# A change to a kernel

A Trainium2 kernel in Tile. Each change is traced through the code before it is run; then its result is given, and at the end why.

## The inputs

From the reference program:

~~~python
D_MODEL = 1024
BATCH = 1
SEQ = 256
DEPTH = 1
PLE_DIM = 256
D_FF = 2816
MLA_HEADS = 8
MLA_NOPE = 64
MLA_ROPE = 32
MLA_QK = MLA_NOPE + MLA_ROPE
MLA_V = 64
MLA_Q_RANK = 256
MLA_KV_RANK = 128
ROPE_THETA = 10000.0
DIFF_HEADS = 4
DIFF_QK = 64
DIFF_V = 2 * DIFF_QK
MIX_WIDTH = MLA_HEADS * MLA_V + DIFF_HEADS * DIFF_V
IN_SIZES = (MLA_Q_RANK, MLA_KV_RANK, MLA_ROPE,
            DIFF_HEADS * 2 * DIFF_QK, DIFF_HEADS * 2 * DIFF_QK, DIFF_HEADS * DIFF_V)
N_IN = sum(IN_SIZES)
IN_OFFSETS = [int(v) for v in np.cumsum(IN_SIZES)[:-1]]
Q_BLOCK = 128
EPS = 1e-6
DEPTH_2 = 2
N_EVEN = (DEPTH_2 + 1) // 2
N_ODD = DEPTH_2 // 2
HG_HEADS = 4
HG_DK = 128
HG_DV = 128
HG_WIDTH = HG_HEADS * HG_DK
HG_CHUNK = 32
CV_CH = D_MODEL - HG_HEADS * HG_DV
CV_K = 31
IN_COLS = 4 * HG_WIDTH + 2 * CV_CH
POOL_WINDOWS = (2, 4, 8, 16)
POOL_GROUPS = len(POOL_WINDOWS)
POOL_CH = D_MODEL // POOL_GROUPS
MEM_LEN = 256
XA_HEADS = 4
XA_DH = D_MODEL // XA_HEADS
LN_EPS = 1e-5
RMS_EPS = 1e-6
def setup_inputs(seed=0):
    out = dict(first_inputs(seed))
    for name, value in second_inputs(seed + 1).items():
        if name != "x":
            out[name + "_2"] = value
    return out
def setup_inputs(seed=0):
    import zlib
    import numpy as np
    out = dict(_drawn_inputs(seed))
    spreads = {}
    factors = {'g_ffn1': 5.415,
     'g_mix': 3.133,
     'g_q_lat': 8.0,
     'g_kv_lat': 8.0,
     'g_mla_q': 8.0,
     'g_mla_k': 8.0,
     'g_diff_q': 6.005,
     'g_diff_k': 6.309,
     'g_diff_sub': 5.774,
     'g_ffn2': 7.943,
     'g_ple_in': 8.0,
     'b_ple_gate': 8.0,
     'g_ple_out': 6.263,
     'lb_param_2': 6.795,
     'mem_ln_g_2': 8.0,
     'mem_ln_b_2': 5.492,
     'hg_norm_g_2': 8.0,
     'cv_b_2': 64.0,
     'cv_ln_g_2': 64.0,
     'cv_ln_b_2': 64.0,
     'pool_scale_2': 8.0}
    for name, (base, spread) in spreads.items():
        noise = np.random.default_rng([zlib.crc32(name.encode()), seed]).standard_normal(out[name].shape)
        drawn = base * np.exp(spread * noise) if base else spread * noise
        out[name] = __import__('jax').numpy.asarray(drawn.astype(out[name].dtype))
    for name, factor in factors.items():
        out[name] = (out[name] * factor).astype(out[name].dtype)
    return out
~~~

## The kernel

This version passes the check below. Parts that the changes do not touch are left out, as marked.

~~~python
import math
from collections import deque
import numpy as np
import concourse.bass as bass
import concourse.tile as tile
from concourse import mybir
F32 = mybir.dt.float32
F32R = mybir.dt.float32r
U32 = mybir.dt.uint32
AF = mybir.ActivationFunctionType
ALU = mybir.AluOpType
AX = mybir.AxisListType
P = 128
T = 256
D = 1024
NB = D // P
DFF = 2816
NF = DFF // P
RMS_EPS = 1e-6
LN_EPS = 1e-5
ALPHA = 4.0 ** 0.25
LAM_INIT = 0.2
LOOK_HI = 3
# ... lines 24 to 30 stand in the diff
    return np.asarray(a).reshape(-1, P).T
def rows(a):
    v = np.asarray(a).reshape(1, -1)
    return np.broadcast_to(v, (P, v.shape[1]))
# ... lines 35 to 57 left out
VEC_COLS = dict(g_ffn1=8, g_mix=8, g_ffn2=8, g_ple_in=8, b_ple_gate=8, g_ple_out=8, g_q_lat=2,
                g_kv_lat=1, g_diff_sub=1, hg_norm_g_2=4, cv_b_2=4, cv_ln_g_2=4, cv_ln_b_2=4,
                pool_scale_2=8, mem_ln_g_2=8, mem_ln_b_2=8, ln_mix_g_2=16, ln_mix_b_2=16,
                ln_xa_g_2=16, ln_xa_b_2=16, ln_ffn_g_2=16, ln_ffn_b_2=16, lb_param_2=12,
# ... lines 62 to 71 left out
    same = (i[:, None] // 32) == (i[None, :] // 32)
# ... lines 73 to 86 left out
    bias = np.stack([-(2.0 ** (-8.0 * (h + 1) / 4)) * dist for h in range(4)])
# ... lines 88 to 103 left out
NULL = Null()
class Net:
    def __init__(self, tc=None, aps=None, order=None, dbg=None):
        self.dry = tc is None
        self.order = [] if self.dry else order
        self.packers = {}
        self.pos = 0
        self.prepped = 0
        self.rested = 0
        self.delayed = []
        self.half = {}
        self.loaded = 0
        self.ready = {}
        self.raws = {}
        self.bg = deque()
        self.dbg = dbg
        if self.dry:
            self.nc = self.tc = NULL
            self.aps = {k: NULL for k in ("xT", "pT", "memT", "vec", "const", "bias", "wts", "out")}
            self.pe = self.ve = self.ac = self.po = NULL
        else:
            self.tc, self.nc, self.aps = tc, tc.nc, aps
            self.pe, self.ve, self.ac, self.po = (
                tc.nc.tensor, tc.nc.vector, tc.nc.scalar, tc.nc.gpsimd)
            self.chunks = chunks_of(order)
            self.chunk_of = {}
# ... lines 130 to 137 stand in the diff
        return NULL if self.dry else self.pst.tile([P, w], F32, name=name, tag="st%d" % w, bufs=ST_BUFS[w])
    def ps(self, name):
        return NULL if self.dry else self.pps.tile([P, 512], F32, name=name, tag="ps", bufs=8)
    def vec(self, name, c=0, n=1):
        a = VEC_AT[name] + c
        return self.vt[:, a:a + n]
    def get(self, name, u, width):
        if self.bg:
            try:
                next(self.bg[0])
            except StopIteration:
                self.bg.popleft()
        if self.dry:
            self.order.append((name, u, width))
            return NULL, NULL
        p = self.pos
        assert self.order[p] == (name, u, width), (self.order[p], name, u)
        while self.prepped < min(p + 1 + LOOK_HI, len(self.order)):
            self.prep_hi(self.prepped)
            self.prepped += 1
        while self.rested < min(p + 1 + LOOK_LO, len(self.order)):
            self.prep_lo(self.rested)
            self.rested += 1
        self.pos += 1
        self.tick()
        return self.ready.pop(p)
    def later(self, *fns):
        if self.dry:
            for f in fns:
                f()
# ... lines 168 to 174 stand in the diff
        while self.delayed:
            self.tick()
    def prep_hi(self, i):
        c = self.chunk_of[i]
        while self.loaded < min(c + RAW_BUFS, len(self.chunks)):
            n = self.loaded
            units, at, width = self.chunks[n]
            raw = self.praw.tile([P, 2048], F32, name="raw", tag="raw", bufs=RAW_BUFS)
            src = self.aps["wts"][at:at + P * width].rearrange("(p c) -> p c", p=P)
            self.nc.sync.dma_start(out=raw[:, :width], in_=src)
            self.raws[n] = raw
            self.loaded += 1
        units, _, _ = self.chunks[c]
        off = sum(self.order[j][2] for j in units if j < i)
        w = self.order[i][2]
        raw = self.raws[c][:, off:off + w]
        hi = self.pw.tile([P, 1024], F32R, name="hi", tag="hi", bufs=W_BUFS)
        self.ac.copy(hi[:, :w], raw)
        self.half[i] = (raw, hi)
    def prep_lo(self, i):
        raw, hi = self.half.pop(i)
        w = self.order[i][2]
        lo = self.pw.tile([P, 1024], F32R, name="lo", tag="lo", bufs=W_BUFS)
        self.ve.tensor_tensor(lo[:, :w], raw, hi[:, :w].bitcast(F32), ALU.subtract)
        self.ready[i] = (hi, lo)
    def flush_bg(self):
        while self.bg:
            for _ in self.bg.popleft():
# ... lines 203 to 209 stand in the diff
        seen = set()
        self.packers[name] = lambda inp, u: np.concatenate(
            [src(inp, j, k) for j, k in tiles[8 * u:8 * u + 8]], axis=1)
# ... lines 213 to 231 stand in the diff
    def stream_B(self, name, K, N, kper, src, x, evac, step=None):
        self.packers[name] = lambda inp, u: np.concatenate(
            [src(inp, u * kper + i) for i in range(kper)], axis=1)
        acc = [self.ps("accB"), self.ps("accB")]
        for u in range(K // kper):
            hi, lo = self.get(name, u, kper * N)
            for i in range(kper):
                k = u * kper + i
                xk = x(k) if callable(x) else x[k]
# ... lines 241 to 252 left out
    def split(self, src, gain=None, name="xs"):
        xs = self.Tt(name, F32R)
        self.split_into(xs, src, gain)
        return xs
    def split_later(self, src, name="xs"):
        xs = self.Tt(name, F32R)
        hi = xs[:, :T]
# ... lines 260 to 262 left out
    def split_into(self, xs, src, gain=None):
        hi = xs[:, :T]
# ... lines 265 to 270 left out
    def setup(self):
        nc, po, ve = self.nc, self.po, self.ve
# ... lines 273 to 289 left out
    def stats(self, n, eps, sums):
        return Stats(self, n, eps, sums)
# ... lines 292 to 298 left out
    def debug(self, name, tiles, w=T):
        if self.dbg is not None and not self.dry:
            self.dbg(self, name, tiles, w)
class Stats:
    def __init__(self, net, n, eps, sums):
        self.net, self.n, self.eps, self.sums = net, n, eps, sums
        self.acc = [None, None]
        self.last = [None, None]
        self.k = 0
        self.z = {}
    def add(self, z):
        net = self.net
        sq = net.St("sq")
        net.ac.activation(sq, z, AF.Square)
        self.z[self.k] = z
        for i, v in enumerate((sq, z) if self.sums else (sq,)):
            if self.k == 0:
                self.acc[i] = v
            elif self.k < self.n - 1:
                if self.k == 1:
                    a = net.St("acc%d" % i)
                    net.ve.tensor_tensor(a, self.acc[i], v, ALU.add)
                    self.acc[i] = a
                else:
                    net.ve.tensor_tensor(self.acc[i], self.acc[i], v, ALU.add)
            else:
                self.last[i] = v
        self.k += 1
    def totals(self):
        net = self.net
# ... lines 329 to 340 left out
    def rms(self):
        net = self.net
        tot = self.totals()
        ms = net.st("ms", 2)
        r = net.st("r", 2)
        net.ve.tensor_scalar(ms, tot[:, 0:2], 1.0 / (self.n * P), self.eps, ALU.mult, ALU.add)
        net.po.tensor_tensor(r, ms, net.mhalf[:, :2], ALU.pow)
        return r
    def rms_rows(self, r, *scales):
        net = self.net
        pb = net.ps("pb")
        net.bcast(pb[:, :T], r)
        out = []
        for s in scales:
            rb = net.St("rb")
            net.ac.activation(rb, pb[:, :T], AF.Copy, scale=s)
# ... lines 357 to 362 stand in the diff
        r = net.st("r", 4)
        ve.tensor_scalar(m[:, 0:4], tot[:, 0:4], 1.0 / (self.n * P), None, ALU.mult)
        ve.tensor_tensor(m[:, 4:6], m[:, 2:4], m[:, 2:4], ALU.mult)
        ve.tensor_tensor(m[:, 6:8], m[:, 0:2], m[:, 4:6], ALU.subtract)
# ... lines 367 to 376 stand in the diff
    return w[k * P:(k + 1) * P, j * P:(j + 1) * P]
def row_tiles(nj, K, head=0, korder=None):
    ko = list(korder or range(K))
    t = [(j, k) for k in ko for j in range(head)]
# ... lines 381 to 387 stand in the diff
    for k in range(NB):
        n.nc.sync.dma_start(out=H[k], in_=aps["xT"][:, k * T:(k + 1) * T])
    n.setup()
    def enter(k, h, stat, gain):
        stat.add(h)
        return n.split(h, n.vec(gain, k))
    def ffn(tag, H, xs, stat, wg, wu, wd, after):
        names = (wg, wu)
# ... lines 396 to 406 stand in the diff
                n.later(lambda: ac.activation(s, s, AF.Silu))
                held[j // 2] = s
            else:
# ... lines 410 to 420 stand in the diff
        n.stream_T(tag + "d", row_tiles(NB, NF), lambda inp, j, k: cut(w2(inp, wd), k, j), hd, evac2)
    stat = n.stats(NB, RMS_EPS, False)
    xs = {}
    for k in range(NB):
        xs[k] = enter(k, H[k], stat, "g_ffn1")
    stat2 = n.stats(NB, RMS_EPS, False)
# ... lines 427 to 436 stand in the diff
        h = n.St("h")
        ve.tensor_tensor(h, H[j], o, ALU.add)
        H[j] = h
        x3[j] = enter(j, h, stat3, "g_ffn2")
    n.nc.scalar.preload_act_table_set("silu_and_others")
    n.stream_T("wout", row_tiles(NB, NB, 3, [4, 5, 6, 7, 0, 1, 2, 3]),
               lambda inp, j, k: cut(w2(inp, "w_out"), k, j), yo, evac_out)
    n.debug("h2", [H[k] for k in range(NB)])
    stat4 = n.stats(NB, RMS_EPS, False)
    x4 = {}
    def after2(k, h):
# ... lines 448 to 483 stand in the diff
    return NULL if n.dry else ap.rearrange("p (a b) -> p a b", a=a)
def over(n, ap, b):
    return NULL if n.dry else ap.unsqueeze(2).to_broadcast([P, ap.shape[1], b])
def inv_rms(n, ss, count):
# ... lines 488 to 499 stand in the diff
            c = slice(t * T, (t + 1) * T)
            ve.tensor_tensor_reduce(src[:, c], S[:, c], bias[:, c], 1.0, -3.0e38, ALU.add, ALU.max,
                                    mx[:, t:t + 1])
        ve.tensor_scalar(mx, mx, -1.0, None, ALU.mult)
    E = n.Tt("E")
# ... lines 505 to 511 stand in the diff
def transposed(n, E, name="pt"):
    o = n.ps(name)
    for kb in range(2):
        for t in range(2):
# ... lines 516 to 522 stand in the diff
    for nm in ("rope_q", "rope_k"):
        tab = n.St("rope")
        g = n.vec(nm, 0, 32)
        cs = three(n, n.ct[:, C_CS:C_CS + 128], 2)
        tb = three(n, tab[:, :128], 2)
        if not n.dry:
            po.tensor_tensor(tb[:, :, 0:32], cs[:, :, 0:32], g.unsqueeze(1).to_broadcast([P, 2, 32]), ALU.mult)
            po.tensor_tensor(tb[:, :, 32:48], cs[:, :, 32:48], g[:, 16:32].unsqueeze(1).to_broadcast([P, 2, 16]), ALU.mult)
            po.tensor_tensor(tb[:, :, 48:64], cs[:, :, 48:64], g[:, 0:16].unsqueeze(1).to_broadcast([P, 2, 16]), ALU.mult)
# ... lines 532 to 537 left out
    ac.activation(small[:, 0:2], small[:, 0:2], AF.Exp)
    ve.scalar_tensor_tensor(small[:, 2:3], small[:, 0:1], LAM_INIT, small[:, 1:2], ALU.add, ALU.subtract)
    po.tensor_scalar(small[:, 3:4], n.vec("mla_q"), 96.0 ** -0.5, None, ALU.mult)
    po.tensor_scalar(small[:, 4:5], n.vec("diff_q"), 0.125, None, ALU.mult)
    po.tensor_scalar(small[:, 5:6], n.vec("g_diff_sub"), 1.0 - LAM_INIT, None, ALU.mult)
    bias = []
    for h in range(4):
        b = n.Tt("bias")
        n.nc.gpsimd.dma_start(out=b, in_=n.aps["bias"][h])
# ... lines 547 to 555 stand in the diff
    krot = n.st("krot", 64)
    def evac0(t, o):
        r = rmix()
        for i, (a, b) in enumerate(((0, 256), (256, 384), (384, 416))):
            ac.activation(junk[:, a:b], o[:, a:b], AF.Square, scale=r[:, t:t + 1],
                          accum_out=ss0[:, 2 * i + t:2 * i + t + 1])
# ... lines 562 to 588 left out
    def qk(dst):
        def evac(t, o):
# ... lines 591 to 613 left out
    K = {(t, g): n.Tt("Kn") for t in range(2) for g in range(2)}
    V = {}
    def heads(tl):
        return NULL if n.dry else tl[:, :384].rearrange("p (h d) -> p h d", h=4)
    def nope(dst):
        def evac(t, o):
# ... lines 620 to 650 left out
    def evac_v(dst, scaled):
        def evac(t, o):
            v = n.Tt("v")
            if scaled:
                ac.activation(v, o, AF.Copy, scale=rmix()[:, t:t + 1])
            else:
                ac.copy(v, o)
            dst[t] = v
        return evac
# ... lines 660 to 669 stand in the diff
            o = n.ps("dT")
            for t in range(2):
                pe.transpose(o[:, t * P:(t + 1) * P], src[t][:, h * P:(h + 1) * P], n.ident)
            s = n.St("dT")
            ac.activation(s, o[:, :T], AF.Copy, scale=gain)
            dT[nm, h] = s
    n.stream_B("vd", NB, 512, 2, win(1440, 1952), xm, evac_v(vd, True), step=dtrans)
    mT = {}
    def mtrans(h):
        for nm, src, gain in (("q", Q, small[:96, 3:4]), ("k", K, n.vec("mla_k")[:96])):
            o = n.ps("mT")
            for t in range(2):
                c = (h % 4) * 96
                pe.transpose(o[:96, t * P:(t + 1) * P], src[t, h // 4][:, c:c + 96], n.ident)
            s = n.St("mT")
            ac.activation(s[:96], o[:96, :T], AF.Copy, scale=gain)
            mT[nm, h] = s
    yo = {}
    state = {}
    oD = [n.ps("oD"), n.ps("oD")]
    def diff_s(h):
        parts = []
        for m in range(2):
            S = n.ps("S")
# ... lines 694 to 705 left out
    def pt(h, key):
# ... lines 707 to 720 left out
    def diff_norm():
        for t in range(2):
# ... lines 723 to 727 left out
            u = n.Tt("dn")
            ve.tensor_tensor(three(n, u, 4), three(n, oD[t], 4), over(n, ss, 128), ALU.mult)
            dD[t] = u
    def diff_out(h):
        o = n.ps("oT")
        for t in range(2):
            pe.transpose(o[:, t * P:(t + 1) * P], dD[t][:, h * P:(h + 1) * P], n.ident)
        yo[4 + h] = n.split(o[:, :T], small[:, 5:6], name="yo")
    for i in range(7):
        if i < 4:
            diff_s(i)
        if 0 <= i - 1 < 4:
            mtrans(2 * (i - 1))
# ... lines 741 to 749 stand in the diff
        for t in range(2):
            n.mm(S[:, t * T:(t + 1) * T], mT["q", h][:96, t * P:(t + 1) * P], mT["k", h][:96, :T])
        state["E", h], state["r", h] = softmax_parts(n, S)
    def mla_o(h):
# ... lines 754 to 761 left out
    def mla_half(g):
        for t in range(2):
            u = mD.setdefault(t, n.Tt("mD"))
            for h in range(4 * g, 4 * g + 4):
                ac.activation(u[:, h * 64:(h + 1) * 64], oM[t][:, h * 64:(h + 1) * 64], AF.Copy,
                              scale=state["r", h][:, t:t + 1])
        for b in (2 * g, 2 * g + 1):
            o = n.ps("oT")
            for t in range(2):
                pe.transpose(o[:, t * P:(t + 1) * P], mD[t][:, b * P:(b + 1) * P], n.ident)
            yo[b] = n.split(o[:, :T], name="yo")
    for i in range(8 + 3):
        if i < 8:
            mla_s(i)
        if 0 <= i - 2 < 8:
            pt(i - 2, None)
        if 3 <= i < 7:
            diff_out(i - 3)
        if 0 <= i - 3 < 8:
# ... lines 781 to 786 stand in the diff
    out = {}
    def run():
        st = n.stats(NB, LN_EPS, True)
# ... lines 790 to 802 stand in the diff
    ve, ac = n.ve, n.ac
    t = n.St("nt")
    ve.tensor_tensor(t, z, pb[:, :T], ALU.mult)
    ve.tensor_tensor(t, t, pb[:, T:], ALU.add)
    x = xs_dst = None
    if keep is not None and k in keep:
        x = keep[k]
    else:
        x = n.St("x")
        if keep is not None:
            keep[k] = x
    ac.activation(x, t, AF.Identity, scale=n.vec(g, k), bias=n.vec(b, k))
    if xs is not None:
        xs[k] = n.split(x)
class Lazy:
    def __init__(self, n, st, g, b, off=0, keep=None):
        self.n, self.st, self.g, self.b, self.off = n, st, g, b, off
        self.xs, self.keep, self.pb = {}, {}, None
        if keep:
            self.keep.update(keep)
    def __call__(self, k):
        while k not in self.xs:
            self.make(len(self.xs))
        return self.xs[k]
    def start(self):
        if self.pb is None:
            self.pb = self.st.norm()
    def make(self, k):
        self.start()
        n, ve, ac = self.n, self.n.ve, self.n.ac
        t = n.St("nt")
        ve.tensor_tensor(t, self.st.z[k], self.pb[:, :T], ALU.mult)
        ve.tensor_tensor(t, t, self.pb[:, T:], ALU.add)
        x = self.keep.get(k)
        if x is None:
            x = self.keep[k] = n.St("x")
        g, b = n.vec(self.g, self.off + k), n.vec(self.b, self.off + k)
        ac.activation(x, t, AF.Identity, scale=g, bias=b)
        xs = self.xs[k] = n.Tt("xs", F32R)
        ac.activation(xs[:, :T], t, AF.Identity, scale=g, bias=b)
        ve.tensor_tensor(xs[:, T:], x, xs[:, :T].bitcast(F32), ALU.subtract)
def mem_kv(n, l, mx):
    KT, V = {}, {}
    def run():
        n.packers["xk%d" % l] = lambda inp, u: np.concatenate(
            [cut(w2(inp, "xa_wk_2", l), k, u) for k in range(NB)], axis=1)
        for j in range(NB):
            o = n.ps("kT")[:, :T]
            hi, lo = n.get("xk%d" % l, j, 1024)
# ... lines 852 to 859 left out
        for half in range(2):
# ... lines 861 to 864 left out
            acc = [n.ps("vB"), n.ps("vB")]
            for u in range(4):
                hi, lo = n.get(nm, u, 1024)
                for i in range(2):
                    k = 2 * u + i
                    c = slice(512 * i, 512 * i + 512)
                    for t in range(2):
                        xh = mx[k][:, t * P:(t + 1) * P]
                        xl = mx[k][:, T + t * P:T + (t + 1) * P]
                        n.mm(acc[t], xh, hi[:, c], start=(k == 0), stop=False)
                        n.mm(acc[t], xl, hi[:, c], start=False, stop=False)
                        n.mm(acc[t], xh, lo[:, c], start=False, stop=(k == NB - 1))
                if u == 3:
                    for t in range(2):
                        v = V[half, t] = n.Tt("V")
                        n.ac.copy(v, acc[t])
# ... lines 881 to 896 stand in the diff
    lt = n.st("lt", 32)
    ve.tensor_tensor(lt[:, 0:4], lp[:, 0:4], lp[:, 4:8], ALU.max)
    ve.tensor_tensor(lt[:, 0:4], lt[:, 0:4], lp[:, 8:12], ALU.max)
    for i in range(3):
        ve.tensor_tensor(lt[:, 4 + 4 * i:8 + 4 * i], lp[:, 4 * i:4 * i + 4], lt[:, 0:4], ALU.subtract)
    ac.activation(lt[:, 4:16], lt[:, 4:16], AF.Exp)
# ... lines 903 to 924 left out
        ac.activation(k, o, AF.Sigmoid, scale=-1.0)
        ve.tensor_tensor(k, k, OML, ALU.mult)
    n.stream_B("hf", NB, 512, 2, win(512), xs, evac_f)
    up, cv = {}, {}
    cst = n.stats(4, LN_EPS, True)
    held = {}
# ... lines 931 to 953 left out
    tap_gen = taps()
# ... lines 955 to 977 left out
                o = n.ps("rest")
# ... lines 979 to 1046 left out
    def evac_g(j, o):
# ... lines 1048 to 1069 left out
    n.stream_T("hg", row_tiles(4, NB), winT(lambda j: 1536 + P * j), xs, evac_g)
    filler.fill(5)
    yo = {}
    for h in range(4):
        o = n.ps("oT")
        for t in range(2):
            pe.transpose(o[:, t * P:(t + 1) * P], O[t][:, h * P:(h + 1) * P], n.ident)
# ... lines 1077 to 1084 stand in the diff
    def conv_out(k):
        if k in yo:
            return yo[k]
        c = k - 4
        t = n.St("nt")
        ve.tensor_tensor(t, cst.z[c], pb[:, :T], ALU.mult)
        ve.tensor_tensor(t, t, pb[:, T:], ALU.add)
        ac.activation(t, t, AF.Silu, scale=n.vec("cv_ln_g_2", c), bias=n.vec("cv_ln_b_2", c))
# ... lines 1093 to 1106 stand in the diff
        for t in range(2):
# ... lines 1108 to 1114 stand in the diff
        ve.tensor_tensor(three(n, dg, 2), NULL if n.dry else n.ident.unsqueeze(1).to_broadcast([P, 2, P]),
                         over(n, r, P), ALU.mult)
        o = n.ps("pt")
        for kb in range(2):
            for t in range(2):
                n.mm(o[:, kb * T + t * P:kb * T + (t + 1) * P],
                     E[:, t * T + kb * P:t * T + (kb + 1) * P], dg[:, t * P:(t + 1) * P])
        s = st["P", h] = n.Tt("PT")
        ac.copy(s, o)
    def pv(h):
        s = st.pop(("P", h))
        for d in range(2):
            o = n.ps("pv")
            c = (2 * h + d) % 4 * P
            for kb in range(2):
                n.mm(o[:, :T], V[h // 2, kb][:, c:c + P], s[:, kb * T:(kb + 1) * T],
                     start=(kb == 0), stop=(kb == 1))
            yo[2 * h + d] = n.split(o[:, :T], name="yo")
    for i in range(4 + 2):
        if i < 4:
            sc(i)
        if 0 <= i - 1 < 4:
# ... lines 1137 to 1151 stand in the diff
                ve.scalar_tensor_tensor(z, X[j], ALPHA, o, ALU.mult, ALU.add)
# ... lines 1153 to 1202 stand in the diff
                keep[k] = n.St("xp", 272)
                po.memset(keep[k][:, 0:16], 0.0)
            lz = Lazy(n, st, "ln_ffn_g_2", "ln_ffn_b_2", 0,
                      keep={k: keep[k][:, 16:272] for k in range(NB)})
            lz.start()
            xs = (lz, keep)
            X = lz.keep
        else:
            pb = st.norm()
            for k in range(NB):
# ... lines 1213 to 1216 left out
                ac.activation(x, t, AF.Identity, scale=n.vec("ln_ffn_g_2", NB + k),
                              bias=n.vec("ln_ffn_b_2", NB + k))
                n.nc.sync.dma_start(out=n.aps["out"][:, k * T:(k + 1) * T], in_=x)
def pool_mixer(n, X, xs, evac, filler):
    ac, ve, po = n.ac, n.ve, n.po
    lz, pad = xs
    px = {}
    def block(k):
        g = k // 2
        w = 2 << g
        t = n.St("nt")
        ve.tensor_tensor(t, lz.st.z[k], lz.pb[:, :T], ALU.mult)
        ve.tensor_tensor(t, t, lz.pb[:, T:], ALU.add)
        ac.activation(X[k], t, AF.Identity, scale=n.vec(lz.g, k), bias=n.vec(lz.b, k))
        src, s, sh = pad[k], None, 1
        while sh < w:
            d = n.St("ws", 272)
            ve.tensor_tensor(d[:, 2 * sh - 1:272], src[:, 2 * sh - 1:272], src[:, sh - 1:272 - sh], ALU.add)
            src = d
            sh *= 2
        c = C_CNT + 16 * g
        ve.tensor_tensor(src[:, 16:16 + w - 1], src[:, 16:16 + w - 1], n.ct[:, c:c + w - 1], ALU.mult)
        ve.scalar_tensor_tensor(src[:, 16:272], src[:, 16:272], 1.0 / w, X[k], ALU.mult, ALU.subtract)
        px[k] = n.split(src[:, 16:272], name="px")
    def get(k):
        while k not in px:
            block(len(px))
        return px[k]
    for k in range(NB):
        get(k)
        filler.fill(1)
    n.debug("ffn0", [X[k] for k in range(NB)])
    n.stream_T("pool", row_tiles2(), lambda inp, j, k: pool_cut(inp, j, k), get, evac)
def row_tiles2():
    return [(j, 2 * (j // 2) + i) for j in range(NB) for i in range(2)]
def pool_cut(inp, j, k):
    return inp["pool_w_2"][0, j // 2][(k % 2) * P:(k % 2 + 1) * P, (j % 2) * P:(j % 2 + 1) * P]
# ... lines 1254 to 1262 stand in the diff
        units = list(range(i, min(i + 2, len(order))))
        width = sum(order[u][2] for u in units)
        out.append((units, at, width))
        at += P * width
    return out
def plan():
    n = Net()
    whole(n)
    return n.order, n.packers
def pack_inputs(inputs, order, packers):
    inp = {k: np.asarray(v) for k, v in inputs.items()}
    parts = []
    for units, _, _ in chunks_of(order):
        parts.append(np.concatenate([packers[order[u][0]](inp, order[u][1]) for u in units], axis=1).reshape(-1))
    const, bias = shape_constants()
# ... lines 1278 to 1285 left out
def build(tc, aps, order, dbg=None):
    net = Net(tc, aps, order, dbg)
    with tc.tile_pool(name="c", bufs=1) as pc, tc.tile_pool(name="raw", bufs=RAW_BUFS) as praw, \
            tc.tile_pool(name="w", bufs=W_BUFS) as pw, tc.tile_pool(name="T", bufs=T_BUFS) as pT, \
            tc.tile_pool(name="S", bufs=S_BUFS) as pS, tc.tile_pool(name="st", bufs=8) as pst, \
            tc.tile_pool(name="ps", bufs=8, space=bass.MemoryType.PSUM) as pps, tc.manual_schedule():
        net.pc, net.praw, net.pw, net.pT, net.pS, net.pst, net.pps = pc, praw, pw, pT, pS, pst, pps
        whole(net)
    assert net.pos == len(order)
def kernel(**inputs):
    import concourse.bacc as bacc
    from concourse.bass_utils import run_bass_kernel_spmd
    order, packers = plan()
    arrays = pack_inputs(inputs, order, packers)
    nc = bacc.Bacc("TRN2", target_bir_lowering=False, num_devices=1)
    aps = {k: nc.dram_tensor(k, v.shape, mybir.dt.from_np(v.dtype), kind="ExternalInput").ap()
           for k, v in arrays.items()}
    aps["out"] = nc.dram_tensor("out", [P, NB * T], F32, kind="ExternalOutput").ap()
# ... lines 1304 to 1308 left out
~~~

## The check

Each version is built for the chip and then run in the instruction-level simulator with its race detector on. The run must end, and the outputs must be finite and agree with the reference within bounds. A version can fail by a data race, a semaphore race, a deadlock, NaN or inf, wrong values, a read of memory that it has not written, or a refusal by the build. The simulator fills memory that was never written with NaN and refuses most reads of bytes that still belong to an earlier tile. Tile gives a tile its slot at its first write; tiles of one tag take their slots in the order in which the code first writes them, while other ready work may be reordered; a deadlock over slots is found when the kernel is built.

## Change 1, to the kernel above

~~~diff
--- before.py
+++ after.py
@@ -24,7 +24,7 @@
 LOOK_LO = 2
 RAW_BUFS = 3
 W_BUFS = 5
-T_BUFS = 47
+T_BUFS = 46
 S_BUFS = 38
 ST_BUFS = {2: 48, 4: 12, 6: 4, 8: 12, 32: 6, 64: 2}
 def blocks(a):
@@ -130,8 +130,8 @@
             for c, (units, _, _) in enumerate(self.chunks):
                 for u in units:
                     self.chunk_of[u] = c
-    def Tt(self, name, dt=F32):
-        return NULL if self.dry else self.pT.tile([P, 512], dt, name=name, tag="T", bufs=T_BUFS)
+    def Tt(self, name, dt=F32, w=512):
+        return NULL if self.dry else self.pT.tile([P, w], dt, name=name, tag="T", bufs=T_BUFS)
     def St(self, name, w=T):
         return NULL if self.dry else self.pS.tile([P, w], F32, name=name, tag="S", bufs=S_BUFS)
     def st(self, name, w):
@@ -168,7 +168,7 @@
         else:
             self.delayed.append(list(fns))
     def tick(self):
-        for fns in self.delayed:
+        for fns in list(self.delayed):
             fns.pop(0)()
         self.delayed = [f for f in self.delayed if f]
     def settle(self):
@@ -203,7 +203,7 @@
                 pass
     def mm(self, out, a, b, start=True, stop=True, **k):
         self.pe.matmul(out, a, b, start=start, stop=stop, **k)
-    def stream_T(self, name, tiles, src, x, evac, order=None):
+    def stream_T(self, name, tiles, src, x, evac, w=T):
         left = {}
         for j, k in tiles:
             left[j] = left.get(j, 0) + 1
@@ -213,19 +213,18 @@
         acc = {}
         for t, (j, k) in enumerate(tiles):
             if t % 8 == 0:
-                w = 128 * min(8, len(tiles) - t)
-                hi, lo = self.get(name, t // 8, w)
+                hi, lo = self.get(name, t // 8, P * min(8, len(tiles) - t))
             if j not in acc:
                 acc[j] = self.ps("acc")
             c = 128 * (t % 8)
-            o = acc[j][:, :T]
+            o = acc[j][:, :w]
             xk = x(k) if callable(x) else x[k]
             first, last = j not in seen, left[j] == 1
             seen.add(j)
             left[j] -= 1
-            self.mm(o, hi[:, c:c + P], xk[:, :T], start=first, stop=False)
-            self.mm(o, hi[:, c:c + P], xk[:, T:], start=False, stop=False)
-            self.mm(o, lo[:, c:c + P], xk[:, :T], start=False, stop=last)
+            self.mm(o, hi[:, c:c + P], xk[:, :w], start=first, stop=False)
+            self.mm(o, hi[:, c:c + P], xk[:, w:2 * w], start=False, stop=False)
+            self.mm(o, lo[:, c:c + P], xk[:, :w], start=False, stop=last)
             if last:
                 evac(j, o)
                 del acc[j]
@@ -357,6 +356,8 @@
             out.append(rb)
         return out
     def norm(self):
+        return self.norm_rows(self.norm_cols())
+    def norm_cols(self):
         net, ve = self.net, self.net.ve
         tot = self.totals()
         m = net.st("m", 8)
@@ -367,10 +368,85 @@
         ve.tensor_scalar(m[:, 6:8], m[:, 6:8], 0.0, self.eps, ALU.max, ALU.add)
         net.po.tensor_tensor(r[:, 0:2], m[:, 6:8], net.mhalf[:, :2], ALU.pow)
         ve.scalar_tensor_tensor(r[:, 2:4], m[:, 2:4], -1.0, r[:, 0:2], ALU.mult, ALU.mult)
+        return r
+    def norm_rows(self, r):
+        net = self.net
         pb = net.ps("pb")
         net.bcast(pb[:, :T], r[:, 0:2])
         net.bcast(pb[:, T:], r[:, 2:4])
         return pb
+class Rows:
+    def __init__(self, net, stats, scales=None):
+        self.net, self.stats, self.scales = net, stats, scales
+        self.ready, self.pending = False, []
+        net.later(lambda: None, self.columns, self.rows)
+    def columns(self):
+        self.r = self.stats.rms() if self.scales else self.stats.norm_cols()
+    def rows(self):
+        net = self.net
+        if self.scales:
+            self.rb = self.stats.rms_rows(self.r, *self.scales)
+        else:
+            pb = self.stats.norm_rows(self.r)
+            both = net.Tt("rows")
+            net.ac.copy(both, pb)
+            self.rb = (both[:, :T], both[:, T:])
+        self.ready = True
+        for i, f in enumerate(self.pending):
+            if i == 0:
+                f()
+            else:
+                net.later(*([lambda: None] * (i - 1) + [f]))
+    def when(self, f):
+        if self.ready:
+            f()
+        else:
+            self.pending.append(f)
+    def after(self, f):
+        return lambda *a: self.when(lambda: f(*a))
+class Norm:
+    W = T + 2
+    def __init__(self, net, name, off=0):
+        self.net, self.g, self.b, self.off = net, name + "_g_2", name + "_b_2", off
+        self.stats = Stats(net, NB, LN_EPS, True)
+        self.xs, self.keep = {}, {}
+    def add(self, k, z):
+        n, ve, ac, po = self.net, self.net.ve, self.net.ac, self.net.po
+        W = self.W
+        g, b = n.vec(self.g, self.off + k), n.vec(self.b, self.off + k)
+        xs = self.xs[k] = n.Tt("xs", F32R, 2 * W)
+        for i, v in enumerate((g, b)):
+            c = T + i
+            po.tensor_copy(xs[:, c:c + 1], v)
+            po.tensor_tensor(xs[:, W + c:W + c + 1], v, xs[:, c:c + 1].bitcast(F32), ALU.subtract)
+        ac.activation(xs[:, :T], z, AF.Copy, scale=g)
+        ve.scalar_tensor_tensor(xs[:, W:W + T], z, g, xs[:, :T].bitcast(F32), ALU.mult, ALU.subtract)
+        self.stats.add(z)
+        if k == NB - 1:
+            self.rows = Rows(n, self.stats)
+    def apply(self, o, name):
+        n, ve = self.net, self.net.ve
+        R, NM = self.rows.rb
+        t = n.St(name)
+        c = n.st("c", 2)
+        n.ac.copy(c, o[:, T:T + 2])
+        ve.tensor_tensor(t, o[:, :T], R, ALU.mult)
+        ve.scalar_tensor_tensor(t, NM, c[:, 0:1], t, ALU.mult, ALU.add)
+        return t, c[:, 1:2]
+    def values(self):
+        n, ve, ac = self.net, self.net.ve, self.net.ac
+        for k in range(NB):
+            while not self.rows.ready:
+                yield
+            R, NM = self.rows.rb
+            x = n.St("x")
+            z = self.stats.z[k]
+            ve.tensor_tensor(x, z, R, ALU.mult)
+            ve.tensor_tensor(x, x, NM, ALU.add)
+            ac.activation(x, x, AF.Identity, scale=n.vec(self.g, self.off + k),
+                          bias=n.vec(self.b, self.off + k))
+            self.keep[k] = x
+            yield
 def w2(inp, name, l=0):
     return inp[name][l]
 def cut(w, k, j):
@@ -381,7 +457,7 @@
     return t + [(j, k) for j in range(head, nj) for k in ko]
 def glu_tiles(nj, K, head):
     return row_tiles(2 * nj, K, head)
-def first_block(n):
+def first_block(n, filler):
     ac, ve, po, pe = n.ac, n.ve, n.po, n.pe
     aps = n.aps
     H = [n.St("h") for _ in range(NB)]
@@ -396,11 +472,9 @@
         tiles = glu_tiles(NF, NB, 0)
         hd = {}
         held = {}
-        rbs = []
+        rows = Rows(n, stat, (1.0, 0.5))
         def evac(j, o):
-            if not rbs:
-                rbs.extend(stat.rms_rows(stat.rms(), 1.0, 0.5))
-            rb = rbs[0]
+            rb = rows.rb[0]
             if j % 2 == 0:
                 s = n.St("s")
                 ve.tensor_tensor(s, o, rb, ALU.mult)
@@ -410,11 +484,12 @@
                 s = held.pop(j // 2)
                 ve.tensor_tensor(s, s, o, ALU.mult)
                 hd[j // 2] = n.split_later(s, name="hd")
-        n.stream_T(tag + "gu", tiles, lambda inp, j, k: cut(w2(inp, names[j % 2]), k, j // 2), xs, evac)
+        n.stream_T(tag + "gu", tiles, lambda inp, j, k: cut(w2(inp, names[j % 2]), k, j // 2), xs,
+                   rows.after(evac))
         n.settle()
         def evac2(j, o):
             h = n.St("h")
-            ve.tensor_tensor(h, o, rbs[1], ALU.mult)
+            ve.tensor_tensor(h, o, rows.rb[1], ALU.mult)
             ve.tensor_tensor(h, h, H[j], ALU.add)
             H[j] = h
             after(j, h)
@@ -427,10 +502,41 @@
     xm = {}
     def after1(k, h):
         xm[k] = enter(k, h, stat2, "g_mix")
+    px = {}
+    def ple_input():
+        for _ in range(30):
+            yield
+        for k in range(2):
+            pt = n.St("pt")
+            n.nc.gpsimd.dma_start(out=pt, in_=aps["pT"][:, k * T:(k + 1) * T])
+            yield
+            px[k] = n.split(pt, name="px")
+            yield
+    n.bg.append(ple_input())
     n.nc.scalar.preload_act_table_set("silu_and_others")
     ffn("f1", H, xs, stat, "w_ffn1_gate", "w_ffn1_up", "w_ffn1_down", after1)
     n.debug("h1", [H[k] for k in range(NB)])
-    yo = mixer(n, xm, stat2)
+    n.flush_bg()
+    pstat = n.stats(NB, RMS_EPS, False)
+    pp = {}
+    def evac_p(j, o):
+        pp[j] = n.St("pp")
+        ac.copy(pp[j], o)
+        pstat.add(pp[j])
+    def ple_proj():
+        n.stream_T("pproj", row_tiles(NB, 2), lambda inp, j, k: cut(w2(inp, "w_ple_proj"), k, j), px, evac_p)
+        yield
+    filler.gens.insert(0, ple_proj())
+    yo = mixer(n, xm, stat2, filler)
+    filler.through(0)
+    prow = Rows(n, pstat, (1.0,))
+    def ple_norm():
+        while not prow.ready:
+            yield
+        for j in range(NB):
+            ve.scalar_tensor_tensor(pp[j], pp[j], n.vec("g_ple_out", j), prow.rb[0], ALU.mult, ALU.mult)
+            yield
+    n.bg.append(ple_norm())
     stat3 = n.stats(NB, RMS_EPS, False)
     x3 = {}
     def evac_out(j, o):
@@ -448,36 +554,24 @@
         x4[k] = enter(k, h, stat4, "g_ple_in")
     ffn("f2", H, x3, stat3, "w_ffn2_gate", "w_ffn2_up", "w_ffn2_down", after2)
     n.debug("h3", [H[k] for k in range(NB)])
-    pt = [n.St("pt") for _ in range(2)]
-    px = {}
-    for k in range(2):
-        n.nc.gpsimd.dma_start(out=pt[k], in_=aps["pT"][:, k * T:(k + 1) * T])
-        px[k] = n.split(pt[k], name="px")
-    pstat = n.stats(NB, RMS_EPS, False)
-    pp = {}
-    def evac_p(j, o):
-        s = n.St("pp")
-        ac.copy(s, o)
-        pstat.add(s)
-        pp[j] = s
-    n.stream_T("pproj", row_tiles(NB, 2), lambda inp, j, k: cut(w2(inp, "w_ple_proj"), k, j), px, evac_p)
+    n.flush_bg()
     x5 = {}
-    rows5 = []
+    row4 = Rows(n, stat4, (1.0,))
     def evac_g(j, o):
-        if not rows5:
-            rows5.extend(stat4.rms_rows(stat4.rms(), 1.0))
-            rows5.extend(pstat.rms_rows(pstat.rms(), 1.0))
-        ve.scalar_tensor_tensor(pp[j], pp[j], n.vec("g_ple_out", j), rows5[1], ALU.mult, ALU.mult)
         s = n.St("gate")
-        ve.tensor_tensor(s, o, rows5[0], ALU.mult)
+        ve.tensor_tensor(s, o, row4.rb[0], ALU.mult)
         ac.activation(s, s, AF.Sigmoid, bias=n.vec("b_ple_gate", j))
-        ve.tensor_tensor(s, s, pp[j], ALU.mult)
-        h = n.St("h")
-        ve.tensor_tensor(h, H[j], s, ALU.add)
-        H[j] = h
-        x5[j] = n.split(h)
+        def rest():
+            ve.tensor_tensor(s, s, pp[j], ALU.mult)
+            H[j] = h = n.St("h")
+            ve.tensor_tensor(h, s, HP[j], ALU.add)
+            x5[j] = n.split(h)
+        n.later(rest)
+    HP = list(H)
     n.nc.scalar.preload_act_table_set("sigmoid_and_others")
-    n.stream_T("pgate", row_tiles(NB, NB), lambda inp, j, k: cut(w2(inp, "w_ple_gate"), k, j), x4, evac_g)
+    n.stream_T("pgate", row_tiles(NB, NB), lambda inp, j, k: cut(w2(inp, "w_ple_gate"), k, j), x4,
+               row4.after(evac_g))
+    n.settle()
     n.debug("h4", [H[k] for k in range(NB)])
     return H, x5
 def three(n, ap, a):
@@ -488,12 +582,14 @@
     w = ss.shape[1] if not n.dry else 0
     n.ve.tensor_scalar(ss, ss, 1.0 / count, RMS_EPS, ALU.mult, ALU.add)
     n.po.tensor_tensor(ss, ss, n.mhalf[:, :w], ALU.pow)
-def softmax_parts(n, S, bias=None):
+def softmax_parts(n, S, bias=None, scale=1.0):
     ve, ac = n.ve, n.ac
     mx = n.st("mx", 2)
     src = S
     if bias is None:
         ve.tensor_reduce(mx, three(n, S, 2), AX.X, ALU.max, negate=True)
+        if scale != 1.0:
+            ve.tensor_scalar(mx, mx, scale, None, ALU.mult)
     else:
         src = n.Tt("sb")
         for t in range(2):
@@ -505,7 +601,8 @@
     sm = n.st("sm", 2)
     for t in range(2):
         c = slice(t * T, (t + 1) * T)
-        ac.activation(E[:, c], src[:, c], AF.Exp, bias=mx[:, t:t + 1], accum_out=sm[:, t:t + 1])
+        ac.activation(E[:, c], src[:, c], AF.Exp, bias=mx[:, t:t + 1], scale=scale,
+                      accum_out=sm[:, t:t + 1])
     rc = n.st("rc", 2)
     ve.reciprocal(rc, sm)
     return E, rc
@@ -516,7 +613,7 @@
             n.pe.transpose(o[:, kb * T + t * P:kb * T + (t + 1) * P],
                            E[:, t * T + kb * P:t * T + (kb + 1) * P], n.ident)
     return o
-def mixer(n, xm, stat):
+def mixer(n, xm, stat, filler):
     ac, ve, po, pe = n.ac, n.ve, n.po, n.pe
     n.nc.scalar.preload_act_table_set("natural_log_exp_and_others")
     ropes = []
@@ -547,9 +644,8 @@
         bias.append(b)
     rm = []
     def rmix():
-        if not rm:
-            rm.append(stat.rms())
-        return rm[0]
+        return NULL if n.dry else rm[0]
+    n.later(lambda: None, lambda: rm.append(stat.rms()))
     lat = {}
     ss0 = n.st("ss0", 6)
     junk = n.Tt("junk")
@@ -660,10 +756,13 @@
     def up(name, heads_, size, a, b):
         return lambda inp, k: np.ascontiguousarray(
             w2(inp, name)[k * P:(k + 1) * P].reshape(P, heads_, size)[:, :, a:b]).reshape(P, -1)
+    filler.fill(1)
     n.stream_B("qup", 2, 512, 2, up("w_q_up", 8, 96, 0, 64), lx, nope(Q))
     n.stream_B("qrp", 2, 256, 2, up("w_q_up", 8, 96, 64, 96), lx, rope)
+    filler.fill(1)
     n.stream_B("kup", 1, 512, 1, up("w_kv_up", 8, 128, 0, 64), lambda k: lx[2], nope(K))
     n.stream_B("vup", 1, 512, 1, up("w_kv_up", 8, 128, 64, 128), lambda k: lx[2], evac_v(V, False))
+    filler.fill(1)
     dT = {}
     def dtrans(h):
         for nm, src, gain in (("q", qd, small[:, 4:5]), ("k", kd, n.vec("diff_k"))):
@@ -741,9 +840,12 @@
             mtrans(2 * (i - 1) + 1)
         if 0 <= i - 2 < 4:
             pt(i - 2, None)
+        if i < 5:
+            filler.fill(1)
         if 0 <= i - 3 < 4:
             diff_o(i - 3)
     diff_norm()
+    filler.fill(1)
     oM = {}
     def mla_s(h):
         S = n.ps("S")
@@ -781,6 +883,8 @@
             mla_o(i - 3)
         if i - 3 == 4:
             mla_half(0)
+        if i in (1, 4, 7, 9):
+            filler.fill(1)
     mla_half(1)
     return yo
 def mem_norm(n):
@@ -790,13 +894,17 @@
         for k in range(NB):
             m = n.St("mem")
             n.nc.gpsimd.dma_start(out=m, in_=n.aps["memT"][:, k * T:(k + 1) * T])
+            yield
             st.add(m)
             yield
+        r = st.norm_cols()
         yield
-        pb = st.norm()
+        yield
+        pb = st.norm_rows(r)
         yield
         for k in range(NB):
             norm_block(n, pb, st.z[k], "mem_ln_g_2", "mem_ln_b_2", k, out, None)
+            yield
             yield
     return out, run()
 def norm_block(n, pb, z, g, b, k, xs, keep):
@@ -881,16 +989,23 @@
                 yield
     return KT, V, run()
 class Filler:
-    def __init__(self, gen):
-        self.gen = gen
-    def fill(self, c=10 ** 6):
+    def __init__(self, *gens):
+        self.gens = list(gens)
+        self.at = 0
+    def step(self):
+        while self.at < len(self.gens):
+            try:
+                next(self.gens[self.at])
+                return True
+            except StopIteration:
+                self.at += 1
+        return False
+    def fill(self, c):
         for _ in range(c):
-            if self.gen is None:
-                return
-            try:
-                next(self.gen)
-            except StopIteration:
-                self.gen = None
+            self.step()
+    def through(self, i):
+        while self.at <= i and self.step():
+            pass
 def hybrid(n, H, xs, filler):
     ac, ve, po, pe = n.ac, n.ve, n.po, n.pe
     lp = n.vec("lb_param_2", 0, 12)
@@ -1077,8 +1192,6 @@
         y = n.St("y")
         ve.scalar_tensor_tensor(y, o[:, :T], n.vec("hg_norm_g_2", h), sg[h], ALU.mult, ALU.mult)
         yo[h] = n.split(y, name="yo")
-    while n.bg and n.bg[0] is tap_gen and filler.gen is not None and len(cv) < 4:
-        filler.fill(1)
     n.flush_bg()
     pb = cst.norm()
     filler.fill(2)
@@ -1093,14 +1206,17 @@
         yo[k] = n.split(t, name="yo")
         return yo[k]
     return conv_out
-def cross(n, l, lz, KT, V, filler):
+def cross(n, l, ln, KT, V):
     ac, ve, po, pe = n.ac, n.ve, n.po, n.pe
     qT = {}
     def evac_q(j, o):
-        qT[j] = n.St("qT")
-        ac.activation(qT[j], o, AF.Copy, scale=1.0 / 16)
-    n.stream_T("xq%d" % l, row_tiles(NB, NB, 3), lambda inp, j, k: cut(w2(inp, "xa_wq_2", l), k, j),
-               lz, evac_q)
+        t, c = ln.apply(o, "qT")
+        n.later(lambda: ac.activation(t, t, AF.Identity, bias=c))
+        qT[j] = t
+    n.stream_T("xq%d" % l, row_tiles(NB, NB), lambda inp, j, k: cut(w2(inp, "xa_wq_2", l), k, j),
+               ln.xs, ln.rows.after(evac_q), Norm.W)
+    n.settle()
+    values = ln.values()
     st, yo = {}, {}
     def sc(h):
         S = n.ps("S")
@@ -1108,7 +1224,7 @@
             for b in range(2):
                 n.mm(S[:, t * T:(t + 1) * T], qT[2 * h + b][:, t * P:(t + 1) * P], KT[2 * h + b],
                      start=(b == 0), stop=(b == 1))
-        st["E", h] = softmax_parts(n, S)
+        st["E", h] = softmax_parts(n, S, scale=1.0 / 16)
     def pt(h):
         E, r = st.pop(("E", h))
         dg = n.St("dgr")
@@ -1137,15 +1253,14 @@
             pt(i - 1)
         if 0 <= i - 2 < 4:
             pv(i - 2)
+        for _ in range(2):
+            next(values, None)
+    for _ in values:
+        pass
     return yo
-def second_block(n, H, xs, memx):
+def second_block(n, H, xs, KT, V, filler):
     ac, ve, po, pe = n.ac, n.ve, n.po, n.pe
-    KT, V = {}, {}
-    fl = {}
-    for l in range(2):
-        KT[l], V[l], g = mem_kv(n, l, memx)
-        fl[l] = Filler(g)
-    def residual(X, stat, scale=None):
+    def residual(X, norm, scale=None):
         def evac(j, o):
             z = n.St("z")
             if scale is None:
@@ -1153,50 +1268,46 @@
             else:
                 ac.activation(z, o, AF.Copy, scale=n.vec(scale, j))
                 ve.scalar_tensor_tensor(z, X[j], ALPHA, z, ALU.mult, ALU.add)
-            stat.add(z)
+            norm(j, z)
         return evac
     X = {k: H[k] for k in range(NB)}
     for l in range(2):
-        st = n.stats(NB, LN_EPS, True)
+        ln = Norm(n, "ln_mix", l * NB)
         if l == 0:
-            yo = hybrid(n, X, xs, fl[0])
-            fl[0].fill(2)
+            yo = hybrid(n, X, xs, filler)
             n.stream_T("abo", row_tiles(NB, NB, 3), lambda inp, j, k: cut(w2(inp, "ab_w_out_2"), k, j),
-                       yo, residual(X, st))
+                       yo, residual(X, ln.add))
         else:
-            pool_mixer(n, X, xs, residual(X, st, "pool_scale_2"), fl[1])
-        lz = Lazy(n, st, "ln_mix_g_2", "ln_mix_b_2", l * NB)
-        lz.start()
-        fl[l].fill()
-        yo = cross(n, l, lz, KT[l], V[l], None)
-        X = lz.keep
+            pool_mixer(n, X, xs, residual(X, ln.add, "pool_scale_2"), filler)
+        filler.through(1 + l)
+        yo = cross(n, l, ln, KT[l], V[l])
+        X = ln.keep
         n.debug("mix%d" % l, [X[k] for k in range(NB)])
-        st = n.stats(NB, LN_EPS, True)
         n.nc.scalar.preload_act_table_set("silu_and_others")
+        ln = Norm(n, "ln_xa", l * NB)
         n.stream_T("xo%d" % l, row_tiles(NB, NB), lambda inp, j, k, l=l: cut(w2(inp, "xa_wo_2", l), k, j),
-                   yo, residual(X, st))
-        lz = Lazy(n, st, "ln_xa_g_2", "ln_xa_b_2", l * NB)
-        lz.start()
-        if l == 0:
-            fl[1].fill(3)
+                   yo, residual(X, ln.add))
         hd, held = {}, {}
         def evac(j, o):
+            t, c = ln.apply(o, "s")
             if j % 2 == 0:
-                s = held[j // 2] = n.St("s")
-                ac.activation(s, o, AF.Silu)
+                held[j // 2] = t
+                n.later(lambda: ac.activation(t, t, AF.Silu, bias=c))
             else:
                 s = held.pop(j // 2)
-                ve.tensor_tensor(s, s, o, ALU.mult)
+                ve.scalar_tensor_tensor(s, t, c, s, ALU.add, ALU.mult)
                 hd[j // 2] = n.split_later(s, name="hd")
-        n.stream_T("g%d" % l, row_tiles(2 * NF, NB, 4),
+        n.bg.append(ln.values())
+        n.stream_T("g%d" % l, row_tiles(2 * NF, NB),
                    lambda inp, j, k, l=l: cut(w2(inp, ("ffn_wg_2", "ffn_wu_2")[j % 2], l), k, j // 2),
-                   lz, evac)
+                   ln.xs, ln.rows.after(evac), Norm.W)
         n.settle()
-        X = lz.keep
+        n.flush_bg()
+        X = ln.keep
         n.debug("xa%d" % l, [X[k] for k in range(NB)])
         st = n.stats(NB, LN_EPS, True)
         n.stream_T("d%d" % l, row_tiles(NB, NF), lambda inp, j, k, l=l: cut(w2(inp, "ffn_wd_2", l), k, j),
-                   hd, residual(X, st))
+                   hd, residual(X, lambda j, z: st.add(z)))
         if l == 0:
             keep = {}
             for k in range(NB):
@@ -1254,9 +1365,12 @@
 def whole(n):
     memx, gen = mem_norm(n)
     n.bg.append(gen)
-    H, xs = first_block(n)
-    n.flush_bg()
-    second_block(n, H, xs, memx)
+    KT, V, gens = {}, {}, {}
+    for l in range(2):
+        KT[l], V[l], gens[l] = mem_kv(n, l, memx)
+    filler = Filler(gens[0], gens[1])
+    H, xs = first_block(n, filler)
+    second_block(n, H, xs, KT, V, filler)
 def chunks_of(order):
     out, at = [], 0
     for i in range(0, len(order), 2):
~~~

### Trace

1. Hunks in order.
- `T_BUFS` goes 47 to 46; `Tt` takes a width.
- `tick` iterates over a copy; `stream_T` takes `w`.
- `norm` splits into `norm_cols` and `norm_rows`; new classes `Rows` and `Norm` (T tiles of 516 columns).
- `first_block`: `Rows` in `ffn`; `ple_input` and `ple_norm` in `bg`; `pproj` moves into `filler`, so eight `pp` S tiles are written in the mixer.
- `pgate` defers its tail; `softmax_parts` takes `scale`.
- `mixer`: `rmix` is deferred; thirteen `filler.fill(1)` calls appear.
- `mem_norm` gains yields; `Filler` takes several generators.
- `cross` and `second_block` use `Norm`; `whole` builds both `mem_kv` generators first.

2. T space. `n.Tt("xs", F32R, 2 * W)` is 516 × 4 = 2064 bytes, and a tag is sized to its largest tile. 46 × 2064 = 94,944 against 47 × 2048 = 96,256. Rounded up to 2080 bytes per slot the total is 95,680. The pool does not grow.

3. Widened matmul. `o = acc[j][:, :w]` with w = 258 is 1032 bytes, inside the 2 KiB bank that the Trainium skill's PSUM page gives as the limit for one output. `xk[:, w:2 * w]` covers columns 258 to 515, and `Norm.add` writes 0 to 257 and 258 to 515: data through `ac` and `ve`, columns 256, 257, 514 and 515 through `po`. No column is unwritten. Pool touches only SBUF here.

4. Algebra. Columns 256 and 257 give c0 = Wᵀg and c1 = Wᵀb. `apply` forms o·R + NM·c0, and c1 enters as the later bias. R is r, and NM is −m·r from `r[:, 2:4]`. In `cross`, the factor 1/16 moves to `AF.Exp` with `scale`, and `mx` is multiplied by it too. The values agree.

5. Could pended evacuations run in a wrong order? In `g0`, get 0 ticks the empty lambda, get 1 `columns`, get 2 `rows`; j = 0 and 1 are pending then. `rows` runs evac(0), which queues Silu 0, then queues evac(1). After its matmuls j = 2 evacuates at once. At get 3, Silu 0 runs first, then evac(1) pops `held[0]`. The order 0, 2, 1, 3 keeps each pair intact. Banks: at most three accumulators plus `pb`, of eight.

6. Could a flush spin on `while not prow.ready: yield`? `prow` is made before `wout`, whose eight gets give the three ticks. `flush_bg` comes after `f2`. `rm[0]` needs two ticks before the first mixer evacuation; 416 columns per k in a 1024-column weight tile allow at most two k per get, so at least four gets precede it. `HP` is bound before `stream_T`, and `settle` completes `x5`.

7. Filler schedule. After the insert the generators are `ple_proj`, kv 0, kv 1. The first fill, before `qup`, runs all of `pproj`. The second meets StopIteration and enters kv 0. The K loop of `mem_kv` does one `get` per j; its tail, with the `KT` allocation and any yield, is left out. The V loop shows its yield inside `for u`, one per get. With the same step in K, kv steps fall so: after `qrp` 1, after `vup` 2, i = 0 to 4 of the diff loop 3 to 7, after `diff_norm` 8, then four in the MLA loop, 12 in all.

8. S tiles in the mixer: is 38 enough? Live up to `wout`: eight H (`ve.tensor_tensor(h, H[j], o, ALU.add)` reads them) and eight `pp` (read in `ple_norm`). `pstat` also keeps `acc[0]` and `last[0]`, since `prow = Rows(n, pstat, (1.0,))` comes only after `mixer` returns. That is 18. At i = 4, `mtrans(6)` and `mtrans(7)` finish sixteen `s = n.St("mT")` tiles, none of which is read before `mla_s`, after this loop. That is 34. The former version held 24 there, without `pp`, the statistics and early keys. kv 0 has by then made six `KT` tiles (steps 1 to 6).

9. If `KT` lies in tag S, 34 + 6 = 40 exceeds 38. `KT[2 * h + b]` is used unsliced as a 256-column operand, which is the S width. The last `mT` writes would then need a slot that only `mla_s`, `wout`, `pgate` or `cross` frees, all later in the code and dependent on these writes: a slot cycle.

10. Does the other tag avoid it? Suppose each `KT` is a T tile. In the `f2` down stream all 22 `hd` tiles are read by every j, so all remain live until j = 7 starts. `x4` has seven tiles by j = 6. `memx` has eight, since kv 1 still reads them. kv 0 at 12 steps has eight `KT` and the two `V` of half 0. 22 + 7 + 8 + 8 + 2 = 47 against 46. That is one over at j = 6, but j = 7 reads `hd[0]` for the last time and frees it, so it need not deadlock. With `KT` outside T the count is 39, and fits. A denser packing, for example two keys in one T tile, would fit both tags.

11. PSUM during fills: `oD` 2, `vB` 2 and `oM` 2 leave two banks for short-lived tiles; tight, but no certain cycle from the printed lines. `ST_BUFS[2]` = 48 covers the new `c` tiles.

12. Weighing. Arithmetic, initialisation and evacuation order hold. The strongest fault is slot demand: keys and `pp` made early and held across the mixer and `f2`, and the `pstat` tiles across the mixer, with S unchanged and T one slot smaller. If `KT` lies in tag S, that tag overflows with tiles freed only later, which the build would report as a deadlock. The hidden `KT` allocation leaves room for doubt. The forecast is a deadlock over slots.

Verdict before the run: it deadlocks (chance of passing: 35 in 100).

### Result

The version deadlocked.

~~~text
DeadlockException: Deadlock detected!
Tile mT_3632 (needed by I-3633, InstActivation from kernel.py::784) is waiting for a slot of tag 'S' of pool 'S' (bufs=38); all of that tag's slots are held by KT_3080, KT_3159, KT_3340, KT_3427, KT_3519, KT_3613, acc0_2886, h_1874, h_1965, h_2056, h_2142, h_2234, h_2324, h_2416, h_2502, mT_3379, mT_3384, mT_3389, mT_3394, mT_3466, mT_3471, mT_3476, mT_3481, mT_3558, mT_3563, mT_3568, mT_3573, mT_3622, mT_3627, pp_2871, pp_2882, pp_2895, pp_2907, pp_2925, pp_2937, pp_2949, pp_2961, sq_2963.
Tile raw_3713 (needed by I-3714, InstDMACopy from kernel.py::184) is waiting for a slot of tag 'raw' (without tag= or offset=, a tile's tag is its name) of pool 'raw' (bufs=3); all of that tag's slots are held by raw_3243, raw_3397, raw_3583.
If the tiles on a line above must be live at the same time, raise bufs= for their tag or give some of them another tag.
  line 1418, in kernel: with tile.TileContext(nc) as tc:
~~~

## Trying a fix

Steps 8 and 9 found it. The `S` line lists eight `h`, eight `pp`, `acc0`, `sq`, six `KT` and fourteen `mT`: 38. `mT_3632` is the fifteenth. The `if i < 5` fills made four of those keys early; they must wait until `mla_s` starts releasing `mT`.

~~~diff
--- before.py
+++ after.py
@@ -841,6 +841,4 @@
         if 0 <= i - 2 < 4:
             pt(i - 2, None)
-        if i < 5:
-            filler.fill(1)
         if 0 <= i - 3 < 4:
             diff_o(i - 3)
~~~

With two keys at i = 4 the demand is 18 + 16 + 2 = 36, and the fill after `diff_norm` makes it 37 of 38. `mla_s` then frees two slots per head, while four fills add one each. The mixer leaves seven keys. Hybrid fills may still run on into the second key generator, but five steps less far. The unprinted hybrid demand on `S` and the new `Norm` code are the remaining risk. Chance of passing: 66 in 100.

The patched version passed the check.

Sixteen `mT` and the eighteen older tiles leave four slots, and the patched loop needs two of them for keys. The counts 36 and 37 are read from the code; the pass agrees with them but does not measure them. The patched version was not run on a chip. The try was stricter than needed in saying that the four keys "must wait until `mla_s` starts releasing `mT`". By the same count two of them would still fit at the last `mT` write, 38 of 38, and under the patch the fill after `diff_norm` makes one of them before `mla_s` runs. The patch cures the fault. It gives up five fills that placed key streams among the diff heads; they now run later, after `diff_norm` and in the MLA loop, and the steps behind them move on into `hybrid`. The count of keys rested on the left-out K-loop tail.

## Why change 1 failed

The rule comes from the message: tiles that must be live together need a slot each. The `mT` tiles are read only in `mla_s`, after the diff loop, and `KT` only in `cross`, and under `tc.manual_schedule()` each engine issues its instructions in the order written, so neither can make room for the last `mT` writes. The earlier kernel had the same `mtrans` loop, but neither `pp` nor `KT` existed yet: 8 + 16 = 24.

On a chip. The build stops while the instructions are being ordered, so no program exists and nothing reaches a chip.

The trace in hindsight. The forecast was right, by the right cause. Steps 8 and 9 decided it: the result confirms the guess that `KT` lies in tag S, one tile per step. Steps 7 and 9 rested on the left-out tail of the K loop.

Step 10 is a branch the result closes: `KT` is not in T, so the 47 of tag T does not arise, and the patched version passes with `T_BUFS` at 46.

Step 11 is false: "`oD` 2, `vB` 2 and `oM` 2 leave two banks". `oD` is last read in `diff_norm`, since `diff_out` reads `dD`. `vB` first appears at kv step 9, after it. So `oD` and `vB` are not held together; by those counts four banks remain.

To carry over. When a filler moves a stream into an earlier phase, add the tiles it leaves live to those of that phase, tag by tag, at the point where most are held and none has met its last reader, and compare with `bufs`.
